# A change to a kernel

A Trainium2 kernel in Tile. Each change is traced through the code before it is run; then its result is given, and at the end why.

## The inputs

From the reference program:

~~~python
D_MODEL = 1024
BATCH = 1
SEQ = 1024
DEPTH = 1
DEC_BATCH = 8
DEC_SEQ = 4
PAST_LEN = 2048
PAGE_SIZE = 128
D_MIX = D_MODEL
D_CONV = D_MIX // 4
CONV_WIDTH = 31
H_HGRN = 4
DK_HGRN = 128
D_HGRN = D_MIX // 2
DV_HGRN = D_HGRN // H_HGRN
HGRN_CHUNK = 64
HEAD_DIM = 64
D_ATTN = D_MIX - D_CONV - D_HGRN
H_ATTN = D_ATTN // HEAD_DIM
KV_HEADS = 2
GROUP = H_ATTN // KV_HEADS
WINDOW = 128
ATTN_BLOCK = 128
NUM_BUCKETS = 32
MAX_DISTANCE = 128
D_FF = 4 * D_MODEL
N_MOD = 6
EPS = 1e-6
IN_SIZES = (D_CONV, D_CONV, H_HGRN * DK_HGRN, H_HGRN * DK_HGRN, D_HGRN, D_HGRN,
            D_ATTN, KV_HEADS * HEAD_DIM, KV_HEADS * HEAD_DIM)
IN_WIDTH = sum(IN_SIZES)
kernel_name = "hymba_conv_hgrn2_swa_adaln_step"
_drawn_inputs = setup_inputs
def setup_inputs(seed: int = 0) -> dict:
    key = jax.random.key(seed)
    ks = jax.random.split(key, 26)
    f32 = jnp.float32
    def nrm(k, shape, scale=1.0):
        return scale * jax.random.normal(k, shape, f32)
    w_buf = min(WINDOW, PAST_LEN)
    return {
        "x_prompt": nrm(ks[0], (BATCH, SEQ, D_MODEL)),
        "x_sample": nrm(ks[1], (DEC_BATCH, DEC_SEQ, D_MODEL)),
        "cache_conv": nrm(ks[2], (DEPTH, DEC_BATCH, CONV_WIDTH - 1, D_CONV), 0.5),
        "state_hgrn": nrm(ks[3], (DEPTH, DEC_BATCH, H_HGRN, DK_HGRN, DV_HGRN), 0.5),
        "cache_swa_k": nrm(ks[4], (DEPTH, DEC_BATCH, w_buf, KV_HEADS, HEAD_DIM)),
        "cache_swa_v": nrm(ks[5], (DEPTH, DEC_BATCH, w_buf, KV_HEADS, HEAD_DIM)),
        "c_prompt": nrm(ks[6], (BATCH, D_MODEL)),
        "c_sample": nrm(ks[7], (DEC_BATCH, D_MODEL)),
        "rel_bias": nrm(ks[8], (NUM_BUCKETS, H_ATTN), 0.5),
        "w_ada": nrm(ks[9], (DEPTH, D_MODEL, N_MOD * D_MODEL), 0.5 * D_MODEL ** -0.5),
        "b_ada": nrm(ks[10], (DEPTH, N_MOD * D_MODEL), 0.02),
        "norm_mix_g": 1 + nrm(ks[11], (DEPTH, D_MODEL), 0.05),
        "w_in": nrm(ks[12], (DEPTH, D_MODEL, IN_WIDTH), D_MODEL ** -0.5),
        "conv_w": nrm(ks[13], (DEPTH, CONV_WIDTH, D_CONV), CONV_WIDTH ** -0.5),
        "conv_b": nrm(ks[14], (DEPTH, D_CONV), 0.02),
        "conv_ln_g": 1 + nrm(ks[15], (DEPTH, D_CONV), 0.05),
        "conv_ln_b": nrm(ks[16], (DEPTH, D_CONV), 0.02),
        "hgrn_lb": nrm(ks[17], (DEPTH, H_HGRN * DK_HGRN), 0.5),
        "hgrn_norm_g": 1 + nrm(ks[18], (DEPTH, DV_HGRN), 0.05),
        "attn_sinks": nrm(ks[19], (DEPTH, H_ATTN), 0.5),
        "w_out": nrm(ks[20], (DEPTH, D_MIX, D_MODEL), D_MIX ** -0.5),
        "norm_mlp_g": 1 + nrm(ks[21], (DEPTH, D_MODEL), 0.05),
        "w_up": nrm(ks[22], (DEPTH, D_MODEL, D_FF), D_MODEL ** -0.5),
        "w_down": nrm(ks[23], (DEPTH, D_FF, D_MODEL), D_FF ** -0.5),
        "final_g": 1 + nrm(ks[24], (D_MODEL,), 0.05),
    }
def setup_inputs(seed=0):
    import zlib
    import numpy as np
    out = dict(_drawn_inputs(seed))
    spreads = {}
    factors = {'rel_bias': 16.349,
     'conv_b': 8.0,
     'conv_ln_g': 8.0,
     'conv_ln_b': 44.129,
     'hgrn_norm_g': 8.0,
     'attn_sinks': 64.0,
     'norm_mlp_g': 4.067}
    for name, (base, spread) in spreads.items():
        noise = np.random.default_rng([zlib.crc32(name.encode()), seed]).standard_normal(out[name].shape)
        drawn = base * np.exp(spread * noise) if base else spread * noise
        out[name] = __import__('jax').numpy.asarray(drawn.astype(out[name].dtype))
    for name, factor in factors.items():
        out[name] = (out[name] * factor).astype(out[name].dtype)
    return out
~~~

## The kernel

This version passes the check below. Parts that the changes do not touch are left out, as marked.

~~~python
from contextlib import ExitStack
import numpy as np
import concourse.bass as bass
import concourse.tile as tile
from concourse import mybir
from concourse.masks import make_identity
from concourse._compat import with_exitstack
F32 = mybir.dt.float32
F32R = mybir.dt.float32r
U8 = mybir.dt.uint8
AF = mybir.ActivationFunctionType
ALU = mybir.AluOpType
AX = mybir.AxisListType
PSUM = bass.MemoryType.PSUM
DRAM = bass.MemoryType.DRAM
P = 128
D = 1024
KD = D // P
NP = 1024
NB = 8
NI = 4
NS = NB * NI
T = NP + NS
CW = 352
NCH = T // CW
SP = NP - 2 * CW
FF = 4096
CONV = 31
EPS = 1e-6
NEG = -1e30
NC = 9
LW = 383
TZ = 32 * 384
# ... lines 34 to 39 left out
):
    nc = tc.nc
    pool = lambda st, **k: st.enter_context(tc.tile_pool(**k))
# ... lines 43 to 60 left out
    tt = nc.vector.tensor_tensor
    vcopy = nc.vector.tensor_copy
    scopy = nc.scalar.copy
    act = nc.scalar.activation
    def psum(src, tag, shape):
        n = int(np.prod(shape[1:]))
        v = src.tile([P, 512], F32, tag=tag, name="ps" + tag)[: shape[0], :n]
        return v.rearrange("p (a b) -> p a b", b=shape[2]) if len(shape) == 3 else v
# ... lines 69 to 71 left out
    def bc3(ap, n):
        return ap.unsqueeze(2).to_broadcast([ap.shape[0], ap.shape[1], n])
    def bcm(ap, n):
        return ap.unsqueeze(1).to_broadcast([ap.shape[0], n, ap.shape[1]])
    def v3(ap, b):
        return ap.rearrange("p (a b) -> p a b", b=b)
    def W(n=T, p=P):
        return wpool.tile([P, T], F32, tag="W", name="W")[:p, :n]
    def H(n=516, p=P):
        return hp.tile([P, 516], F32, tag="H", name="H")[:p, :n]
    def S(n, p=P, tag=None):
        return sm.tile([P, n], F32, tag=tag or f"s{n}", name="s")[:p]
# ... lines 84 to 86 left out
    ident = cp.tile([P, P], F32, name="ident")
    make_identity(nc, ident)
    ones = cp.tile([P, P], F32, name="ones")
    nc.vector.memset(ones, 1.0)
    id32 = cp.tile([P, 32], F32, name="id32")
    for j in range(4):
        nc.vector.tensor_copy(id32[j * 32 : j * 32 + 32, :], ident[j * 32 : j * 32 + 32, j * 32 : j * 32 + 32])
    mhalf = cp.tile([P, 16], F32, name="mhalf")
    nc.vector.memset(mhalf, -0.5)
    big_m = big.tile([P, KD, T], F32, name="big_m")
    hh = big.tile([P, KD, T], F32R, name="hh")
    hl = big.tile([P, KD, T], F32R, name="hl")
    mod = cp.tile([P, 48, 9], F32, name="mod")
    s1 = cp.tile([P, KD, 9], F32, name="s1")
    s2 = cp.tile([P, KD, 9], F32, name="s2")
    xsp = dp.tile([P, KD, T], F32, name="xsp")
    def rms_rstd(rstd, ss, inv):
        nc.gpsimd.tensor_scalar(out=rstd, in0=ss, scalar1=inv, scalar2=EPS, op0=ALU.mult, op1=ALU.add)
        nc.gpsimd.tensor_tensor(out=rstd, in0=rstd, in1=mhalf[: rstd.shape[0], : rstd.shape[1]], op=ALU.pow)
    def ring(parts, n):
        raw = rp.tile([P, D], F32, tag="wr", name="wr")
        v = v3(raw, n)
        for lo, hi, src in parts:
            load(v[:, :, lo:hi], src)
        wh = rp.tile([P, D], F32R, tag="wh", name="wh")
        wl = rp.tile([P, D], F32R, tag="wl", name="wl")
        scopy(wh, raw)
        tt(out=wl, in0=raw, in1=wh.bitcast(F32), op=ALU.subtract)
        return v3(wh, n), v3(wl, n)
    wcol = lambda w, n0, n1: w[0, :, n0:n1].rearrange("(k p) n -> p k n", p=P)
    def gemm(pt, wh, wl, order, rhs, c, first=True, last=True):
        for i, k in enumerate(order):
            a, b = rhs(k, c)
            mm(pt, lhsT=wh[:, k, :], rhs=a, start=(first and i == 0), stop=False)
            mm(pt, lhsT=wh[:, k, :], rhs=b, start=False, stop=False)
            mm(pt, lhsT=wl[:, k, :], rhs=a, start=False, stop=(last and i == len(order) - 1))
        return pt
    def hrhs(k, c):
        return hh[:, k, c * CW : (c + 1) * CW], hl[:, k, c * CW : (c + 1) * CW]
    vT = cp.tile([P, 89], F32, name="vT")
    bT = cp.tile([P, 48], F32, name="bT")
    cT = cp.tile([P, KD, 32], F32, name="cT")
    half = cp.tile([P, 5], F32, name="half")
    vec = lambda nm, i=0: vT[:, vo[nm] + i : vo[nm] + i + 1]
    nc.gpsimd.memset(cT, 0.0)
    pc = pso([P, KD, 9])
    for k in range(KD):
        tr(pc[:, k, :], cst[:, k * P : (k + 1) * P], ident[:9, :9])
    cth = v3(H(KD * 9), 9)
    act(cth, pc, AF.Tanh, scale=0.5)
    ts(out=cth, in0=cth, scalar1=0.5, scalar2=0.5, op0=ALU.mult, op1=ALU.add)
    tt(out=cT[:, :, 0:9], in0=cth, in1=pc, op=ALU.mult)
    fold = cp.tile([P, 9], F32, name="fold")
    brow = H(P, 48)
    vrow = H(P, 89)
    snk = cp.tile([P, 4], F32, name="snk")
    snr = cp.tile([P, 1], F32, name="snr")
    tabl = cp.tile([33, 4], F32, name="tabl")
    nc.vector.memset(tabl, 1.0)
    oneh = H(384, 33)
    masks = cp.tile([P, 5, 32], U8, name="masks")
    mraw = H(160)
    vo = {}
    def small_loads():
        load(fold, c_fold)
        load(brow, b_ada[0].rearrange("(a p) -> a p", p=P))
        yield
        r = 0
        for nm, src, n in (("nmix", norm_mix_g, 8), ("nmlp", norm_mlp_g, 8), ("cb", conv_b, 2), ("lg", conv_ln_g, 2),
                           ("lb", conv_ln_b, 2), ("hg", hgrn_norm_g, 1), ("hlb", hgrn_lb, 4)):
            load(vrow[r : r + n, :], src[0].rearrange("(a p) -> a p", p=P))
            vo[nm] = r
            r += n
            yield
        for ct in range(2):
            load(vrow[r : r + CONV, :], conv_w[0, :, ct * P : (ct + 1) * P])
            vo[f"cw{ct}"] = r
            r += CONV
            yield
        load(tabl[0:32, :], rel_bias)
        load(oneh, c_onehot)
        yield
        load(snk, sinks[0:1, :].to_broadcast([P, 4]))
        for h in range(4):
            load(snr[h * 32 : h * 32 + 32, :], sinks[0:1, h : h + 1].to_broadcast([32, 1]))
            yield
        load(mraw, c_mask.rearrange("p a b -> p (a b)"))
        yield
    hlg = lambda ct: half[:, ct : ct + 1]
    hlb = lambda ct: half[:, 2 + ct : 3 + ct]
    hhg = half[:, 4:5]
    def ada_units(b, early=False):
        st = {}
        def unit(q):
            if q == 0:
                st["p"] = (pso if early and b >= 4 else psa)([P, 512])
            pa, pm = st["p"][:, 0:256], v3(st["p"][:, 256:274], 9)
            if q < 2:
                raw = v3(W(D) if early else rp.tile([P, D], F32, tag="wr", name="wr"), 256)
                load(raw, w_ada[0, q * 512 : (q + 1) * 512, b * 256 : (b + 1) * 256].rearrange("(k p) n -> p k n", p=P))
                for k in range(4):
                    mm(pa[k * 32 : k * 32 + 32, :], lhsT=cT[:, q * 4 + k, :], rhs=raw[:, k, :], start=(q == 0), stop=(q == 1))
                if q == 1:
                    st["m"] = H(256)
                    scopy(st["m"], pa)
                    if not early:
                        unit(2)
            else:
                for i in range(2):
                    mm(pm[:, i, :], lhsT=st["m"][:, i * P : (i + 1) * P], rhs=fold, start=True, stop=True)
                tt(out=mod[:, b * 2 : b * 2 + 2, :], in0=pm, in1=bc3(bT[:, b * 2 : b * 2 + 2], 9), op=ALU.add)
        return [lambda q=q: unit(q) for q in range(3 if early else 2)]
    xts, dgs = {}, {}
    VT = lambda: vp.tile([P, NC, P], F32, tag="V", name="V", bufs=3)
    def x_load(t):
        n = P if t < 8 else NS
        xts[t] = VT().rearrange("p a b -> p (a b)")[:n, :D] if t < 3 else W(D, n)
        load(xts[t], x_prompt[0, t * P : (t + 1) * P, :] if t < 8 else x_sample.rearrange("b i d -> (b i) d"))
    def x_tile(t):
        n = P if t < 8 else NS
        xt = xts[t]
        ss, rs = S(1, n, "xss"), S(1, n, "xrs")
        act(hh[:n, t % 2 * 4 : t % 2 * 4 + 4, 2 * CW : 2 * CW + 256], v3(xt, 256), AF.Square, accum_out=ss)
        rms_rstd(rs, ss, 1.0 / D)
        dgs[t] = sm.tile([P, P], F32, tag="xdg", name="xdg", bufs=4)[:n, :n]
        nc.gpsimd.tensor_scalar(out=dgs[t], in0=ident[:n, :n], scalar1=rs, scalar2=None, op0=ALU.mult)
        for g in range(2):
            px = pso([P, 4, n])
            for k in range(4):
                kk = g * 4 + k
                tr(px[:, k, :], xt[:, kk * P : (kk + 1) * P], ident[:n, :n])
            vcopy(big_m[:, g * 4 : g * 4 + 4, t * P : t * P + n], px)
    def rstd_bc(c):
        pb = pso([P, CW])
        lo, hi = c * CW, (c + 1) * CW
        for t in range(NC):
            a, b = max(lo, t * P), min(hi, t * P + P)
            if a < b:
                dg = dgs[t]
                mm(pb[:, a - lo : b - lo], lhsT=ones[: dg.shape[0], :], rhs=dg[:, a - t * P : b - t * P], start=True, stop=True)
        return pb
    def mod_sample(sv, pb, s, sh, ks, eng=None):
        t2 = (eng or nc.vector).tensor_tensor
        t2(out=sv, in0=big_m[:, ks, NP:T], in1=bcm(pb[:, SP:CW], sv.shape[1]), op=ALU.mult)
        sv4 = sv.rearrange("p k (b i) -> p k b i", i=NI)
        b4 = lambda v: v[:, ks, 1:9].unsqueeze(3).to_broadcast([P, sv.shape[1], NB, NI])
        t2(out=sv4, in0=sv4, in1=b4(s), op=ALU.mult)
        t2(out=sv4, in0=sv4, in1=b4(sh), op=ALU.add)
        def split():
            scopy(hh[:, ks, NP:T], sv)
            t2(out=hl[:, ks, NP:T], in0=sv, in1=hh[:, ks, NP:T].bitcast(F32), op=ALU.subtract)
        return split
    def modulate(c, pb, s, sh, tmp, sv, k0=0, k1=KD, xh={}, eng=None):
        n = CW if c < NCH - 1 else SP
        a = slice(c * CW, c * CW + n)
        if c == NCH - 1:
            split = mod_sample(sv, pb, s, mod[:, sh : sh + KD, :], slice(k0, k1), eng)
        v0 = {}
        for k in range(k0, k1 + 1):
            if k < k1:
                v0[k] = tmp()
                if k in xh:
                    if k % 2:
                        ts(out=v0[k][:, :n], in0=xh[k][:, a], scalar1=s[:, k, 0:1], scalar2=mod[:, sh + k, 0:1], op0=ALU.mult, op1=ALU.add)
                    else:
                        act(v0[k][:, :n], xh[k][:, a], AF.Identity, scale=s[:, k, 0:1], bias=mod[:, sh + k, 0:1])
                    scopy(hh[:, k, a], v0[k][:, :n])
                else:
                    stt(out=v0[k][:, :n], in0=big_m[:, k, a], scalar=s[:, k, 0:1], in1=pb[:, :n], op0=ALU.mult, op1=ALU.mult)
                    act(hh[:, k, a], v0[k][:, :n], AF.Identity, bias=mod[:, sh + k, 0:1])
            if k > k0:
                v, hi, lo = v0[k - 1][:, :n], hh[:, k - 1, a].bitcast(F32), hl[:, k - 1, a]
                if k - 1 in xh:
                    tt(out=lo, in0=v, in1=hi, op=ALU.subtract)
                else:
                    stt(out=lo, in0=v, scalar=mod[:, sh + k - 1, 0:1], in1=hi, op0=ALU.add, op1=ALU.subtract)
        if c == NCH - 1:
            split()
    def s1_part(i):
        a = slice(2 * i, 2 * i + 2)
        stt(out=s1[:, a, :], in0=mod[:, 8 + 2 * i : 10 + 2 * i, :], scalar=1.0,
            in1=bc3(vT[:, vo["nmix"] + 2 * i : vo["nmix"] + 2 * i + 2], 9), op0=ALU.add, op1=ALU.mult)
    tz = dp.tile([1, 4 * TZ + P], F32, name="tz")
    bias = v3(W(D), 256)
    def make_bias():
        pz = pso([P, 384])
        trow = v3(H(P, 33), 32)
        vcopy(trow, bc3(tabl, 32))
        for h in range(4):
            mm(pz[h * 32 : h * 32 + 32, :], lhsT=trow[:, h, :], rhs=oneh, start=True, stop=True)
        zb = H(384)
        scopy(zb, pz)
        store(tz[0, 0 : 4 * TZ].rearrange("(p s) -> p s", s=384), zb)
        for a in range(4):
            o = 127 - 32 * a
            load(bias[a * 32 : a * 32 + 32], tz[0, o : o + 4 * TZ].rearrange("(h x) -> h x", x=TZ)[:, 0 : 32 * LW]
                 .rearrange("h (r s) -> r h s", s=LW)[:, :, 0:256])
    done = set()
    K8 = list(range(KD))
    def proj_units(parts, evac, key=None):
        st = {}
        def unit(c):
            if c == 0 and "w" not in st:
                pre()
            evac(c, gemm(psg([P, CW]), *st["w"], K8, hrhs, c))
            if c == NCH - 1 and key:
                done.add(key)
        def pre():
            st["w"] = ring([(lo, hi, wcol(w_in, n0, n0 + hi - lo)) for lo, hi, n0 in parts], P)
        def quarters(c):
            pt = (psg if c == 0 else pso)([P, CW])
            for p in range(4):
                gemm(pt, *st["w"], K8[2 * p : 2 * p + 2], hrhs, c, first=p == 0, last=p == 3)
                if p < 3:
                    yield
            evac(c, pt)
        return [lambda c=c: unit(c) for c in range(NCH)] + [pre, quarters]
    def lazy(f):
        box = []
        def get():
            if not box:
                box.append(f())
            return box[0]
        return get
    def copy_to(get):
        def f(c, ps):
            scopy(get()[:, c * CW : (c + 1) * CW], ps)
        return f
    qA, qB = big_m[:, 6, :], big_m[:, 7, :]
    kT = lazy(W)
    u_k = proj_units([(0, P, 2816)], copy_to(kT), "k")
    vaf = lazy(W)
    u_v = proj_units([(0, P, 2944)], copy_to(vaf), "va")
    u_qA = proj_units([(0, 64, 2560), (64, 128, 2688)], copy_to(lambda: qA), "qA")
    u_qB = proj_units([(0, 64, 2624), (64, 128, 2752)], copy_to(lambda: qB), "qB")
    conv_g = [lazy(W) for _ in range(2)]
    conv_a = [lambda: big_m[:, 4, :], lambda: big_m[:, 5, :]]
    conv_s = [vp.tile([P, NB, 34], F32, name=f"as{ct}") for ct in range(2)]
    def evac_gate(ct):
        def f(c, ps):
            v = conv_g[ct]()[:, c * CW : (c + 1) * CW]
            act(v, ps, AF.Tanh, scale=0.5)
            ts(out=v, in0=v, scalar1=0.5, scalar2=0.5, op0=ALU.mult, op1=ALU.add)
        return f
    def evac_val(ct):
        def f(c, ps):
            ap, sg, asm = conv_a[ct](), conv_g[ct](), conv_s[ct]
            n = CW if c < NCH - 1 else SP
            if c == 0:
                nc.gpsimd.memset(ap[:, 0:30], 0.0)
            tt(out=ap[:, 30 + c * CW : 30 + c * CW + n], in0=ps[:, :n], in1=sg[:, c * CW : c * CW + n], op=ALU.mult)
            if c == NCH - 1:
                tt(out=asm[:, :, 30:34], in0=v3(ps[:, SP:CW], NI), in1=v3(sg[:, NP:T], NI), op=ALU.mult)
        return f
    u_cg = [proj_units([(0, P, 256 + ct * P)], evac_gate(ct)) for ct in range(2)]
    u_cv = [proj_units([(0, P, ct * P)], evac_val(ct), f"conv{ct}") for ct in range(2)]
    qs = vp.tile([P, 4, NS], F32, name="qs")
    ks = vp.tile([P, 4, NS], F32, name="ks")
    fs = vp.tile([P, 4, NS], F32, name="fs")
    vsm = vp.tile([NS, 4, P], F32, name="vsm")
    Va = VT()
    hd = [dict(Q=lazy(W), K=lazy(W), f=lazy(W), vf=lazy(W)) for _ in range(4)]
    def evac_f(h):
        sc = lambda v: v[:, h : h + 1]
        def f_(c, ps):
            f, K = hd[h]["f"](), hd[h]["K"]()
            n = CW if c < NCH - 1 else SP
            a = slice(c * CW, c * CW + n)
            act(f[:, c * CW : (c + 1) * CW], ps, AF.Tanh, scale=0.5)
            ts(out=K[:, a], in0=f[:, a], scalar1=sc(lbN), scalar2=sc(lbC), op0=ALU.mult, op1=ALU.add)
            if c == NCH - 1:
                ts(out=ks[:, h, :], in0=f[:, NP:T], scalar1=sc(lbN), scalar2=sc(lbC), op0=ALU.mult, op1=ALU.add)
                ts(out=fs[:, h, :], in0=f[:, NP:T], scalar1=sc(lbB), scalar2=sc(lbA), op0=ALU.mult, op1=ALU.add)
            ts(out=f[:, a], in0=f[:, a], scalar1=sc(lbB), scalar2=sc(lbA), op0=ALU.mult, op1=ALU.add)
        return f_
    def evac_q(h):
        def f_(c, ps):
            n = CW if c < NCH - 1 else SP
            scopy(hd[h]["Q"]()[:, c * CW : c * CW + n], ps[:, :n])
            if c == NCH - 1:
                scopy(qs[:, h, :], ps[:, SP:CW])
        return f_
    def evac_g(h):
        def f_(c, ps):
            assert h == 3 or ("op", h) in done
            done.add(("gs", h))
            n = CW if c < NCH - 1 else SP
            parts = [("op", 0, n)] + ([("os", SP, CW)] if c == NCH - 1 else [])
            for key, lo, hi in parts:
                v = big_m[:, 2 + h, c * CW + lo : c * CW + hi]
                late = (key, h) in done
                t = H(CW)[:, : hi - lo] if late else v
# ... lines 379 to 387 left out
    def need(*keys):
        while not all(k in done for k in keys):
            yield
    def values(V, vf):
        for g in range(3):
            tg = range(g * 4, min(g * 4 + 4, NC))
            n = P if g < 2 else NS
            pvt = pso([n, len(tg), P])
            for i, t in enumerate(tg):
                tr(pvt[:, i, :], vf[:, t * P : t * P + n], ident)
            (vcopy if g == 1 else scopy)(V[:n, g * 4 : g * 4 + len(tg), :], pvt)
    def s_conv_prep():
        for g in range(2):
# ... lines 401 to 414 left out
    def s_conv_taps(ct):
        yield from need(f"conv{ct}")
        ap, asm = conv_a[ct](), conv_s[ct]
        pr = big_m[:, ct, 0:NP]
        sa = v3(big_m[:, ct, NP:T], NI)
        w = lambda j: vec(f"cw{ct}", j)
        ts(out=pr, in0=ap[:, 0:NP], scalar1=w(0), scalar2=vec("cb", ct), op0=ALU.mult, op1=ALU.add)
# ... lines 422 to 440 left out
    def s_conv_ln():
        yield from need("taps0", "taps1")
        for t in range(NC):
# ... lines 444 to 446 left out
            for ct in range(2):
                tr(pl[:, ct * P : (ct + 1) * P], big_m[:, ct, sl], ident)
            st, ag, rs = S(6, n, "bst"), S(2, n, "bag"), S(1, n, "brs")
            nc.vector.bn_stats(out=st, in_=pl)
# ... lines 451 to 462 left out
            act(th, z, AF.Tanh)
            stt(out=big_m[:, 0:2, sl], in0=th, scalar=1.0, in1=z, op0=ALU.add, op1=ALU.mult)
            yield
        done.add("mix_a")
    Vh = [lazy(VT) for _ in range(4)]
    def s_values():
        for h in range(4):
            yield from need(("i", h))
            values(Vh[h](), hd[h]["vf"]())
            scopy(vsm[:, h, :], Vh[h]()[:NS, 8, :])
            done.add(("vs", h))
            yield
    def s_hgrn(h):
# ... lines 476 to 478 left out
        A = big_m[:, 2 + h, :NP] if h < 3 else W(NP)
# ... lines 480 to 482 left out
        def level():
            pl = pso([P, 8, 32])
            for c in range(8):
                for j in range(4):
                    a = slice(c * P + j * 32, c * P + j * 32 + 32)
                    mm(pl[j * 32 : j * 32 + 32, c, :], lhsT=K[:, a], rhs=Q[:, a], start=True, stop=True)
            return pl
# ... lines 490 to 496 left out
        while m < P:
            n = NP // (2 * m)
            if m <= 16:
# ... lines 500 to 502 left out
                if m == 16:
                    evs += [lambda a=slice(j * 32, j * 32 + 32): vcopy(A3[a, :, a], Ab[a]) for j in range(4)]
            else:
                evs = []
                for g in range(2):
# ... lines 508 to 513 left out
                    for s in range(0, P, 2 * m):
                        evs.append(lambda s=s, g=g, pl=pl, m=m: scopy(A3[s : s + m, g * 4 : g * 4 + 4, s + m : s + 2 * m],
                                                                     pl[s : s + m, :, s + m : s + 2 * m]))
            pv = pm.rearrange("p (n two) -> p n two", two=2)
# ... lines 518 to 533 left out
        V = Vh[h]()
        S3 = v3(W(NP), P)
        KT = []
        for g in range(2):
            pk = pso([P, 4, P])
            for i in range(4):
                t0 = (g * 4 + i) * P
                tr(pk[:, i, :], K[:, t0 : t0 + P], ident)
            KT.append(v3(H(512), P))
            scopy(KT[g], pk)
        yield
        for g in range(2):
# ... lines 546 to 549 left out
            for i in range(4):
                c = g * 4 + i
                if c == 0:
                    vcopy(S3[:, 0, :], pkv[:, 0, :])
                else:
                    stt(out=S3[:, c, :], in0=S3[:, c - 1, :], scalar=pm[:, c : c + 1], in1=pkv[:, i, :], op0=ALU.mult, op1=ALU.add)
# ... lines 556 to 558 left out
        for g in range(2):
# ... lines 560 to 570 left out
            tt(out=ob, in0=po, in1=bc3(rs, P), op=ALU.mult)
            obs.append(ob)
            yield
        gfirst = ("gs", h) in done
        if gfirst:
            yield from need(("g", h))
        for g in range(2):
            pt = pso([P, 4 * P])
            for i in range(4):
                tr(pt[:, i * P : (i + 1) * P], obs[g][:, i, :], ident)
            v = big_m[:, 2 + h, g * 512 : (g + 1) * 512]
            if gfirst:
                stt(out=v, in0=pt, scalar=hhg, in1=v, op0=ALU.mult, op1=ALU.mult)
# ... lines 584 to 586 left out
    def s_hgrn_sample():
        yield from need(*[("vs", h) for h in range(4)])
        As = vp.tile([NS, 4, NS], F32, name="As")
        ps2 = vp.tile([P, 4, 16], F32, name="ps2")
        ps4 = vp.tile([P, 4, 8], F32, name="ps4")
        bdiag = vp.tile([NS, NB], F32, name="bdiag")
        load(bdiag, c_bdiag)
        def lev():
            pl = pso([NS, 4, NS])
            for h in range(4):
                mm(pl[:, h, :], lhsT=ks[:, h, :], rhs=qs[:, h, :], start=True, stop=True)
            return pl
# ... lines 599 to 612 left out
        osb = vp.tile([P, 4, NS], F32, name="osb")
# ... lines 614 to 619 left out
        for h in range(4):
# ... lines 621 to 623 left out
            for g in range(2):
                S0 = v3(H(512), P)
                load(S0, state_hgrn[0, g * 4 : g * 4 + 4, h].rearrange("b d v -> d b v"))
                S0s.append(S0)
                for i in range(4):
                    bs_ = slice((g * 4 + i) * NI, (g * 4 + i + 1) * NI)
                    mm(po[:, bs_], lhsT=S0[:, i, :], rhs=qs[:, h, bs_], start=False, stop=(g == 1 and i == 3))
            vcopy(osb[:, h, :], po)
            yield
            for g in range(2):
# ... lines 634 to 656 left out
        for h in range(4):
            v = big_m[:, 2 + h, NP:T]
            if ("g", h) in done:
                stt(out=v, in0=pf[:, h, :], scalar=hhg, in1=v, op0=ALU.mult, op1=ALU.mult)
# ... lines 661 to 663 left out
    def s_attn():
# ... lines 665 to 680 left out
        def score(c, kv):
# ... lines 682 to 686 left out
                   start=True, stop=True)
            sb = v3(H(), 258)
            nc.gpsimd.tensor_copy(sb[:, :, 256], snk[:, kv * 2 : kv * 2 + 2])
            stt(out=sb[:, :, s0:256], in0=psc[:, :, s0:256], scalar=0.125, in1=bias[:, kv * 2 : kv * 2 + 2, s0:256],
                op0=ALU.mult, op1=ALU.add)
            nm, den = S(2, P, "nm"), S(2, P, "den")
            nc.vector.tensor_reduce(out=nm, in_=sb[:, :, s0:257], axis=AX.X, op=ALU.max, negate=True)
            for pr in range(2):
                act(sb[:, pr, s0:257], sb[:, pr, s0:257], AF.Exp, bias=nm[:, pr : pr + 1], accum_out=den[:, pr : pr + 1])
            nc.vector.reciprocal(den, den)
            for pr in range(2):
                ts(out=sb[:, pr, s0:256], in0=sb[:, pr, s0:256], scalar1=den[:, pr : pr + 1], scalar2=None, op0=ALU.mult)
            return sb
        def trans(c, kv, sb):
            s0 = 0 if c else 128
            ppt = pso([P, 2, 256])
            for pr in range(2):
                for j in range(s0 // P, 2):
                    tr(ppt[:, pr, j * P : (j + 1) * P], sb[:, pr, j * P : (j + 1) * P], ident)
            pT = v3(H(512), 256)
            scopy(pT[:, :, s0:256], ppt[:, :, s0:256])
            return pT
        def pvm(c, kv, pT):
            j0 = 0 if c else 1
            pov = pso([P, P])
            for pr in range(2):
                for j in range(j0, 2):
                    mm(pov[pr * 64 : pr * 64 + 64, :], lhsT=Va[:, c - 1 + j, kv * 64 : kv * 64 + 64],
                       rhs=pT[:, pr, j * P : (j + 1) * P], start=(j == j0), stop=(j == 1))
            scopy(big_m[:, 6 + kv, c * P : (c + 1) * P], pov)
        us = [(c, kv) for c in range(8) for kv in range(2)]
        sbs, pts = {}, {}
        for i in range(len(us) + 2):
            if i >= 2:
                pvm(*us[i - 2], pts.pop(i - 2))
            if 1 <= i <= len(us):
                pts[i - 1] = trans(*us[i - 1], sbs.pop(i - 1))
            if i < len(us):
                sbs[i] = score(*us[i])
            yield
        done.add("attn")
    def s_attn_sample():
        yield from need("k", "va", "qA", "qB")
        kns = S(NS, P, "kns")
        vcopy(kns, kT()[:, NP:T])
        rep4 = vp.tile([4, 32], F32, name="rep4")
        load(rep4, c_rep)
        bmk = vp.tile([P, NB], F32, name="bmk")
        load(bmk, c_bmask)
        pbs = pso([P, 132])
        for h in range(4):
            mm(pbs[h * 32 : (h + 1) * 32, :], lhsT=rep4, rhs=bias[0:4, h, 0:132], start=True, stop=True)
        bs = vp.tile([P, 132], F32, name="bs")
        scopy(bs, pbs)
        qsm = vp.tile([P, 2, NS], F32, name="qsm")
        vcopy(qsm[:, 0, :], qA[:, NP:T])
        vcopy(qsm[:, 1, :], qB[:, NP:T])
        ssc = W()
        tt(out=v3(ssc[:, :NP], P), in0=bcm(bs[:, 0:128], NB), in1=bc3(bmk, P), op=ALU.add)
        tt(out=v3(ssc[:, NP:T], NI), in0=bcm(bs[:, 128:132], NB), in1=bc3(bmk, NI), op=ALU.add)
        for g in range(3):
            a = slice(g * 512, (g + 1) * 512) if g < 2 else slice(NP, T)
            if g < 2:
                kc = v3(H(512), P)
                load(kc, cache_k[0, g * 4 : g * 4 + 4].rearrange("b s k d -> s b (k d)"))
                pk = pso([P, 4 * P])
                for i in range(4):
                    tr(pk[:, i * P : (i + 1) * P], kc[:, i, :], ident)
                kg = H(512)
                scopy(kg, pk)
                yield
            else:
                kg = kns
            for kv in range(2):
                r = slice(kv * 64, kv * 64 + 64)
                pq = pso([P, a.stop - a.start])
                mm(pq[r, :], lhsT=qsm[r].rearrange("p a b -> p (a b)"), rhs=kg[r, :], start=True, stop=True)
                stt(out=ssc[r, a], in0=pq[r, :], scalar=0.125, in1=ssc[r, a], op0=ALU.mult, op1=ALU.add)
            yield
        nm, dn, ex, rc = (S(1, P, t) for t in ("snm", "sdn", "sex", "src"))
        nc.vector.reduce_max(out=nm, in_=ssc, axis=AX.X)
        ts(out=nm, in0=nm, scalar1=snr, scalar2=-1.0, op0=ALU.max, op1=ALU.mult)
        act(ssc, ssc, AF.Exp, bias=nm, accum_out=dn)
        act(ex, snr, AF.Exp, bias=nm)
        tt(out=dn, in0=dn, in1=ex, op=ALU.add)
        nc.vector.reciprocal(rc, dn)
        ts(out=ssc, in0=ssc, scalar1=rc, scalar2=None, op0=ALU.mult)
        yield
        osm = v3(vp.tile([P, 2 * NS], F32, name="osm"), NS)
        for g in range(3):
            n = 4 if g < 2 else 1
            if g < 2:
                vc = v3(H(512), P)
                load(vc, cache_v[0, g * 4 : g * 4 + 4].rearrange("b s k d -> s b (k d)"))
            pp = pso([P, n, P])
            w = P if g < 2 else NS
            for i in range(n):
                b = g * 4 + i
                tr(pp[:w, i, :], ssc[:, b * P : b * P + w], ident)
            pT = v3(H(n * P), P)
            scopy(pT[:w], pp[:w])
            yield
            pos = pso([P, 2, NS])
            for h in range(4):
                kv, pr = h // 2, h % 2
                d = slice(kv * 64, kv * 64 + 64)
                for i in range(n):
                    l = vc[:, i, d] if g < 2 else Va[:NS, 8, d]
                    mm(pos[pr * 64 : pr * 64 + 64, kv, :], lhsT=l, rhs=pT[:w, i, h * 32 : h * 32 + 32],
                       start=(i == 0), stop=(i == n - 1))
            if g == 0:
                vcopy(osm, pos)
            else:
                tt(out=osm, in0=osm, in1=pos, op=ALU.add)
            yield
        yield from need("attn")
        scopy(big_m[:, 6:8, NP:T], osm)
        done.add("attn_s")
    dense = []
    order = tc.manual_schedule(engines={mybir.EngineType.PE, mybir.EngineType.DVE, mybir.EngineType.Activation, mybir.EngineType.SP})
    with order:
        smalls = small_loads()
        rb = W()
        def rb_chunk(c):
            scopy(rb[:, c * CW : (c + 1) * CW], rstd_bc(c))
        next(smalls)
        for t in range(NC):
            x_load(t)
            next(smalls, None)
        for t in range(NC):
            x_tile(t)
            if t == 0:
                pv = pso([P, 48])
                tr(pv, brow, ident[:48, :48])
                scopy(bT, pv)
            if t in (3, 6):
                rb_chunk(t // 3 - 1)
        ada_e = []
        for p in range(4):
            a, b = ada_units(p, True), ada_units(p + 4, True)
            ada_e.append([a[0], a[1], b[0], a[2], b[1], b[2]])
        pv = pso([P, 89])
        tr(pv, vrow, ident[:89, :89])
        scopy(vT, pv)
        rb_chunk(2)
        xh = {k: VT().rearrange("p a b -> p (a b)")[:, :T] for k in range(3)}
        for c in range(NCH):
            for k in range(3):
                a = slice(c * CW, (c + 1) * CW)
                tt(out=xh[k][:, a], in0=big_m[:, k, a], in1=rb[:, a], op=ALU.mult)
        for i, u in enumerate(ada_e[0]):
            u()
            if i < 2:
                u_cg[i][NCH]()
        parts = [u[NCH + 1](c) for c in range(NCH) for u in u_cg]
        def mod_step(p, c):
            if c == 0:
                s1_part(p)
            modulate(c, rb[:, c * CW : (c + 1) * CW], s1, 0, lambda: H(CW),
                     v3(S(2 * NS), NS) if c == NCH - 1 else None, 2 * p, 2 * p + 2, xh, nc.gpsimd)
        mod_step(0, 0)
        mod_step(0, 1)
        for p in range(4):
            for c in range(NCH):
                for part in parts[2 * c : 2 * c + 2]:
                    next(part, None)
                if c == 1 and p < 3:
                    for u in ada_e[p + 1]:
                        u()
                if (p, c) < (3, 1):
                    mod_step(p + (c + 2) // 3, (c + 2) % 3)
            next(smalls, None)
        for _ in smalls:
            pass
        u_cv[0][NCH]()
        last_load = store(xsp[:, 4, :], big_m[:, 4, :])
    ctx.enter_context(tc.issue_after(last_load.ins))
    vcopy(masks, v3(mraw, 32))
    for k in (5, 0, 1, 6, 7, 2, 3):
        store(xsp[:, k, :], big_m[:, k, :])
    ts(out=half, in0=vT[:, vo["lg"] : vo["lg"] + 5], scalar1=0.5, scalar2=None, op0=ALU.mult)
    lb6 = cp.tile([P, 6, 4], F32, name="lb6")
    lbt, lbe, lbA, lbB, lbC, lbN = (lb6[:, i, :] for i in range(6))
    raw_lb = vT[:, vo["hlb"] : vo["hlb"] + 4]
    tt(out=lbt, in0=raw_lb, in1=raw_lb, op=ALU.subtract)
    act(lbe, lbt, AF.Exp)
    nc.vector.reciprocal(lbt, lbe)
    tt(out=lbe, in0=lbe, in1=lbt, op=ALU.mult)
    tt(out=lbt, in0=lbe, in1=lbe, op=ALU.subtract)
    ts(out=lbB, in0=lbt, scalar1=-0.5, scalar2=0.5, op0=ALU.mult, op1=ALU.add)
    tt(out=lbA, in0=lbt, in1=lbB, op=ALU.add)
    ts(out=lbC, in0=lbA, scalar1=-1.0, scalar2=1.0, op0=ALU.mult, op1=ALU.add)
    ts(out=lbN, in0=lbB, scalar1=-1.0, scalar2=None, op0=ALU.mult)
    for u in (u_cv[0], u_cv[1], u_k, u_v, u_qA, u_qB):
        dense += [(1.0, x) for x in u[:NCH]]
    for h in range(4):
        for u in (u_f[h], u_q[h], u_i[h]):
            dense += [(1.0, x) for x in u[:NCH]]
    for h in range(4):
        dense += [(1.0, x) for x in u_g[h][:NCH]]
    ada_l = [u for b in range(8, 24) for u in ada_units(b)]
    n_tail = 0
    n_early = len(ada_l) - n_tail
    slots = list(range(2, len(dense)))
    at = {}
    for i in range(n_early):
        at.setdefault(slots[int((i + 0.5) * len(slots) / n_early)], []).append(ada_l[i])
    plan = []
    for i, d in enumerate(dense):
        plan.append(d)
        plan += [(0.25, a) for a in at.get(i, [])]
    plan += [(0.25, a) for a in ada_l[n_early:]]
    def s_taps():
        yield from s_conv_taps(0)
        yield from s_conv_taps(1)
    streams = [[s_conv_prep(), 1.0, 0.0], [s_taps(), 1.25, 0.0], [s_attn(), 1.0, 0.0], [s_attn_sample(), 0.5, 0.0]]
    streams.append([s_values(), 1.0, 0.0])
    streams += [[s_hgrn(h), 1.0, 0.0] for h in range(4)]
    streams += [[s_conv_ln(), 1.0, 0.0], [s_hgrn_sample(), 1.0, 0.0]]
    def advance(w):
        for s in list(streams):
            s[2] += s[1] * w
            while s[2] >= 1.0:
                s[2] -= 1.0
                try:
                    next(s[0])
                except StopIteration:
                    streams.remove(s)
                    break
    for i, (w, fn) in enumerate(plan):
        fn()
        advance(w)
        if i == 10:
            make_bias()
    while streams:
        advance(1.0)
    KO = [6, 7, 0, 1, 2, 3, 4, 5]
    for c in range(NCH):
        a = slice(c * CW, (c + 1) * CW)
        for k in KO:
            scopy(hh[:, k, a], big_m[:, k, a])
            tt(out=hl[:, k, a], in0=big_m[:, k, a], in1=hh[:, k, a].bitcast(F32), op=ALU.subtract)
    for k in range(KD):
        load(big_m[:, k, :], xsp[:, k, :])
    p1.close()
    up = pool(ctx, name="up", bufs=6)
    us_ = pool(ctx, name="us", bufs=2)
    wp2 = ExitStack()
    np_ = pool(wp2, name="np_", bufs=2)
    nq_ = pool(wp2, name="nq_", bufs=1)
    stt(out=s2, in0=mod[:, 32:40, :], scalar=1.0, in1=bc3(vT[:, vo["nmlp"] : vo["nmlp"] + 8], 9), op0=ALU.add, op1=ALU.mult)
    def resid(n, c, ps, g0):
        w = CW if c < NCH - 1 else SP
        v = big_m[:, n, c * CW : c * CW + w]
        stt(out=v, in0=ps[:, :w], scalar=mod[:, g0 + n, 0:1], in1=v, op0=ALU.mult, op1=ALU.add)
        if c == NCH - 1:
            t4 = S(NS, P, "rs4")
            tt(out=v3(t4, NI), in0=v3(ps[:, SP:CW], NI), in1=bc3(mod[:, g0 + n, 1:9], NI), op=ALU.mult)
            v = big_m[:, n, NP:T]
            tt(out=v, in0=v, in1=t4, op=ALU.add)
    QB = CW // 4
    def norm2(acc, c):
        lo = c * CW
        pss = psg([QB, 4, 2])
        for i in range(4):
            mm(pss[:, i, :], lhsT=acc[:, i * QB : (i + 1) * QB], rhs=ones[:, 0:2], start=True, stop=True)
        ss, rs = S(4, QB, "nss"), S(4, QB, "nrs")
        vcopy(ss, pss[:, :, 0])
        rms_rstd(rs, ss, 1.0 / D)
        dg = v3(np_.tile([P, CW], F32, tag="nv", name="dg")[:QB], QB)
        tt(out=dg, in0=bcm(ident[:QB, :QB], 4), in1=bc3(rs, QB), op=ALU.mult)
        pb = psg([P, CW])
        mm(pb, lhsT=ones[:QB, :], rhs=dg.rearrange("p a b -> p (a b)"), start=True, stop=True)
        modulate(c, pb, s2, 24, lambda: np_.tile([P, CW], F32, tag="nv", name="nv"),
                 v3(nq_.tile([P, KD * NS], F32, tag="sv", name="sv"), NS) if c == NCH - 1 else None)
    acc = [nq_.tile([P, CW], F32, tag=f"acc{c}", name="acc") for c in range(NCH)]
    for n in range(KD):
        wh, wl = ring([(0, P, wcol(w_out, n * P, (n + 1) * P))], P)
        for c in range(NCH):
            resid(n, c, gemm(pso([P, CW]), wh, wl, KO, hrhs, c), 16)
            sl = slice(c * CW, (c + 1) * CW)
            if n == 0:
                act(acc[c], big_m[:, n, sl], AF.Square)
            else:
                tmp = np_.tile([P, CW], F32, tag="nsq", name="nsq")
                act(tmp, big_m[:, n, sl], AF.Square)
                tt(out=acc[c], in0=acc[c], in1=tmp, op=ALU.add)
            if n == KD - 1:
                norm2(acc[c], c)
    wp2.close()
    fp = pool(ctx, name="fp", bufs=1)
    fg = fp.tile([P, D], F32, name="fg")
    load(fg, final_g.rearrange("(o d) -> o d", o=1).to_broadcast([P, D]))
    G = 4
    NG = FF // P // G
    def up_unit(w, u, c):
        ps = gemm(pso([P, CW]), *w, K8, hrhs, c)
        sl = slice(c * CW, (c + 1) * CW)
        r = us_.tile([P, CW], F32, tag="ur", name="ur")
        v = us_.tile([P, CW], F32, tag="uv", name="uv")
        act(r, ps, AF.Relu)
        act(v, r, AF.Square)
        scopy(u[:, 0, sl], v)
        tt(out=u[:, 1, sl], in0=v, in1=u[:, 0, sl].bitcast(F32), op=ALU.subtract)
    def final_block(t):
# ... lines 992 to 995 left out
        for g in range(2):
            pt = pso([n, 512])
            for k in range(4):
                tr(pt[:, k * P : (k + 1) * P], big_m[:, g * 4 + k, sl], ident)
            jk = fp.tile([P, 512], F32, tag="fjk", name="fjk")
            act(jk[:n], pt, AF.Square, accum_out=ss[:, g : g + 1])
            pts.append(pt)
        nc.gpsimd.tensor_tensor(out=s_, in0=ss[:, 0:1], in1=ss[:, 1:2], op=ALU.add)
        rms_rstd(rs, s_, 1.0 / D)
        yo = fp.tile([P, D], F32, tag="yo", name="yo", bufs=2)
# ... lines 1006 to 1009 left out
    for g in range(NG):
        us, ws = [], []
        for i0 in range(0, G, 2):
            for i in (i0, i0 + 1):
                f = g * G + i
                ws.append(ring([(0, P, wcol(w_up, f * P, (f + 1) * P))], P))
                us.append(up.tile([P, 2, T], F32R, tag="u", name="u"))
            for c in range(NCH):
                for i in (i0, i0 + 1):
                    up_unit(ws[i], us[i], c)
        def urhs(k, c):
            sl = slice(c * CW, (c + 1) * CW)
            return us[k][:, 0, sl], us[k][:, 1, sl]
# ... lines 1023 to 1034 left out
def _bucket(n):
    n = np.maximum(n, 0)
    nf = np.maximum(n, 16).astype(np.float32)
    large = 16 + (np.log(nf / np.float32(16)) / np.float32(np.log(8.0)) * np.float32(16)).astype(np.int32)
    return np.where(n < 16, n, np.minimum(large, 31))
def _constants():
    s = np.arange(P)[:, None]
    s = s % 32
    t = np.arange(32)[None, :]
    mask = np.zeros((P, 5, 32), np.float32)
    for i in range(5):
        mask[:, i, :] = (((s >> i) ^ 1) == (t >> i)) & (((t >> i) & 1) == 1)
    onehot = np.zeros((33, 384), np.float32)
    for j in range(384):
# ... lines 1049 to 1051 left out
        else:
            onehot[32, j] = NEG
    fold = (np.arange(P)[:, None] % 32 == np.arange(9)[None]).astype(np.float32)
    rows = (np.arange(P) % 32) // 4
    bmask = np.where(rows[:, None] == np.arange(NB)[None], 0.0, NEG).astype(np.float32)
    bdiag = (np.arange(NS)[:, None] // NI == np.arange(NB)[None]).astype(np.float32)
    return dict(c_mask=mask, c_onehot=onehot, c_fold=fold, c_bmask=bmask, c_bdiag=bdiag,
                c_rep=np.tile(np.eye(4, dtype=np.float32), (1, 8)))
_INS = ["x_prompt", "x_sample", "cache_conv", "state_hgrn", "cache_swa_k", "cache_swa_v", "c_prompt", "c_sample",
# ... lines 1061 to 1063 left out
_OUTS = [(1, 1024, 1024), (8, 4, 1024), (1, 1, 30, 256), (1, 8, 30, 256), (1, 1, 4, 128, 128), (1, 8, 4, 128, 128),
         (1, 1, 128, 2, 64), (1, 8, 128, 2, 64), (1, 1, 128, 2, 64), (1, 8, 128, 2, 64)]
def kernel(**inputs):
# ... lines 1067 to 1071 left out
    for name in _INS:
        a = np.ascontiguousarray(every[name])
        arrays[f"in_{name}_dram"] = a
        args.append(nc.dram_tensor(f"in_{name}_dram", a.shape, mybir.dt.from_np(a.dtype), kind="ExternalInput").ap())
    for i, shape in enumerate(_OUTS):
        args.append(nc.dram_tensor(f"out_{i}_dram", shape, F32, kind="ExternalOutput").ap())
# ... lines 1078 to 1082 left out
~~~

## The check

Each version is built for the chip and then run in the instruction-level simulator with its race detector on. The run must end, and the outputs must be finite and agree with the reference within bounds. A version can fail by a data race, a semaphore race, a deadlock, NaN or inf, wrong values, a read of memory that it has not written, or a refusal by the build. The simulator fills memory that was never written with NaN and refuses most reads of bytes that still belong to an earlier tile. Tile gives a tile its slot at its first write; tiles of one tag take their slots in the order in which the code first writes them, while other ready work may be reordered; a deadlock over slots is found when the kernel is built.

## Change 1, to the kernel above

~~~diff
--- before.py
+++ after.py
@@ -215,7 +215,7 @@
             for k in range(4):
                 kk = g * 4 + k
                 tr(px[:, k, :], xt[:, kk * P : (kk + 1) * P], ident[:n, :n])
-            vcopy(big_m[:, g * 4 : g * 4 + 4, t * P : t * P + n], px)
+            (scopy if g == 0 and t % 2 else vcopy)(big_m[:, g * 4 : g * 4 + 4, t * P : t * P + n], px)
     def rstd_bc(c):
         pb = pso([P, CW])
         lo, hi = c * CW, (c + 1) * CW
@@ -809,7 +809,6 @@
         rb = W()
         def rb_chunk(c):
             scopy(rb[:, c * CW : (c + 1) * CW], rstd_bc(c))
-        next(smalls)
         for t in range(NC):
             x_load(t)
             next(smalls, None)
@@ -824,7 +823,7 @@
         ada_e = []
         for p in range(4):
             a, b = ada_units(p, True), ada_units(p + 4, True)
-            ada_e.append([a[0], a[1], b[0], a[2], b[1], b[2]])
+            ada_e.append([a[0], a[1], b[0], b[1], a[2], b[2]])
         pv = pso([P, 89])
         tr(pv, vrow, ident[:89, :89])
         scopy(vT, pv)
@@ -836,8 +835,8 @@
                 tt(out=xh[k][:, a], in0=big_m[:, k, a], in1=rb[:, a], op=ALU.mult)
         for i, u in enumerate(ada_e[0]):
             u()
-            if i < 2:
-                u_cg[i][NCH]()
+            if i in (2, 3):
+                u_cg[i - 2][NCH]()
         parts = [u[NCH + 1](c) for c in range(NCH) for u in u_cg]
         def mod_step(p, c):
             if c == 0:
@@ -850,8 +849,8 @@
             for c in range(NCH):
                 for part in parts[2 * c : 2 * c + 2]:
                     next(part, None)
-                if c == 1 and p < 3:
-                    for u in ada_e[p + 1]:
+                if c < 2 and p < 3:
+                    for u in ada_e[p + 1][4 * c : 4 * c + 4]:
                         u()
                 if (p, c) < (3, 1):
                     mod_step(p + (c + 2) // 3, (c + 2) % 3)
~~~

### Trace

1. Hunks in order.
 - Hunk 1: in `x_tile`, the evacuation of `px` (a `pso` bank) into `big_m[:, 0:4, t*P:...]` moves to ScalarE for odd `t`. Shapes are unchanged.
 - Hunk 2: the `next(smalls)` before the `x_load` loop goes. It touches `fold`, `brow`, `vrow` and every later small load.
 - Hunk 3: in each `ada_e` entry, `a[2]` and `b[1]` swap. It touches one psa tile, one pso tile, the "W" raws and the "H" copies `st["m"]`.
 - Hunk 4: the prefetch of the two `u_cg` rings moves from after units 0 and 1 to after units 2 and 3 (tags wr, wh, wl).
 - Hunk 5: `ada_e[p + 1]` is cut into `[0:4]` at c=0 and `[4:8]` at c=1.

2. Hunk 1. Is a ScalarE copy legal here? The source is fp32 PSUM and the destination is fp32 SBUF. The Trainium skill's PSUM page lets ScalarE read PSUM. For t=1 it writes columns 128 to 255 of rows k=0..3, while VectorE writes rows 4..7 from a different `px`, since `pso` is called once per g. Each bank has a single evacuating engine. Tile tracks the writes of `big_m` from either engine, so later `tt(out=xh[k][:, a], in0=big_m[:, k, a], ...)` waits on both. Closed.

3. Hunk 2. The question is which loads have been issued when each small tile is first read. The yields of `small_loads` counted by hand:
 - advance 1: `load(fold, c_fold)`, `load(brow, ...)`.
 - advances 2 to 8: the seven vectors nmix, nmlp, cb, lg, lb, hg, hlb. Their rows are 8+8+2+2+2+1+4 = 27, so rows 0 to 26 of `vrow`.
 - advance 9: `conv_w` for ct=0, rows 27 to 57, `vo["cw0"]` = 27.
 - advance 10: `conv_w` for ct=1, rows 58 to 88, `vo["cw1"]` = 58.
 - after that come `tabl`/`oneh`, the sinks and `mraw`.
 The total of rows is 27 + 31 + 31 = 89, which agrees with `vrow = H(P, 89)` and `vT` of 89 columns.

4. Advances executed before the transposes. Previously there was one before the loop plus one for each of the nine trips of `for t in range(NC)`, ten in all. Now only the nine trips remain. At t=0 the trip does advance 1, so `brow` is loaded before `tr(pv, brow, ident[:48, :48])` in the later `x_tile` loop. `fold` is also in place for `unit(2)`. At t=8 the trip does advance 9, which writes rows 27 to 57. The generator then rests at the yield after ct=0.

5. Is there another advance before `vrow` is read? The `x_tile` loop has none; the building of `ada_e` has none. The next lines are `pv = pso([P, 89])`, `tr(pv, vrow, ident[:89, :89])`, `scopy(vT, pv)`. The next `next(smalls, None)` stands at the end of the p=0 trip of the modulation loop, well after that transpose. So at the transpose rows 58 to 88 of `vrow` have no writer ahead of them in the code.

6. Could Tile place the ct=1 load first? Dependencies follow the order in which instructions are traced: the transpose is traced as a read of all 89 rows, and the later load is a write after that read. It must wait for the transpose. PE and SP are also under `tc.manual_schedule` there. No ordering makes the load precede the read.

7. Could the rows hold valid bytes from elsewhere? `vrow` is one "H" tile, `hp.tile([P, 516], ...)[:89, :128]`, whose only printed writers are the loads of `small_loads`. There is no memset on it. The bytes of partitions 58 to 88 in that slot are either never written, which the simulator fills with NaN, or leftover from an earlier tile. The transpose contracts over all 89 partitions, so this is a true read of them. This is a failure on every schedule.

8. Where would the data go? `vT` columns 58 to 88 are the weights of ct=1, read by `vec(f"cw{ct}", j)` in `s_conv_taps(1)`. `vT` is written once in the printed lines, so the late load of rows 58 to 88 never reaches it. `vo["cw1"]` itself is set by the late advance, so no missing key arises. If the transpose is run as a plain product with the identity, NaN times zero would spoil the other columns too, such as nmix in `s1_part`. Either way the bad read at the transpose comes first.

9. Hunk 3. Does `a[2]` after `b[1]` break anything? For p<4, block p uses `psa` and block p+4 uses `pso` through `early and b >= 4`, so their tiles differ. `a[1]` copies `pa` to `st["m"]`; `a[2]` reads that and writes columns 256 to 273 of its own tile, after the pa groups have stopped. `b[1]` writes another bank. Two "H" tiles are live together; the buffer count of `hp` is left out, so nothing is concluded about it.

10. Hunk 4. `pre` runs after units `b[0]` and `b[1]` of `ada_e[0]`, before `parts` is advanced. `st["w"]` is therefore set by the time `quarters` uses it. The early units take raws from `W(D)`, so they do not share tag wr. Closed.

11. Hunk 5. The entry has six items, so `[0:4]` gives a0, a1, b0, b1 and `[4:8]` gives a2, b2: none lost. `mod_step(p+1, 0)` first runs at c=1, after the second slice, so mod rows 2(p+1) and 8+2(p+1) are written. For p=2 the slices serve p+1=3, and p=3 is excluded. `b[0]` now holds its pso bank from c=0 into c=1, beside the quarter tiles of `parts`: from p=1, four quarter tiles (c=1 and c=2, two each) plus one, five in all. The old order at c=1 from p=1 also had four plus one, so the peak is unchanged; at c=1 of p=0 there are three. No new demand for slots.

12. Weighing: hunks 1, 3, 4 and 5 show no fault in the printed lines, with the slot count of `hp` unseen. Hunk 2 leaves the transpose of `vrow` reading 31 partitions that nothing has written, on every schedule. The forecast is a failed check at that read of unwritten memory; NaN in the convolution of the second channel tile would be its consequence.

Verdict before the run: it reads memory that it has not written, or goes out of bounds (chance of passing: 3 in 100).

### Result

The version produced NaN or inf.

~~~text
NonfiniteError: pso_364 has 3968 nan elements, 34.831460674157306%
~~~

## Trying a fix

Steps 4 and 5 found it. The 3968 NaN elements of `pso_364` are 128 × 31, and 34.83 percent makes the whole 128 × 89: the `pv` of `vrow`, with 31 columns bad. A tenth advance is needed before that transpose; placed after the `x_load` loop, it keeps the loads' earlier start.

~~~diff
--- before.py
+++ after.py
@@ -813,4 +813,5 @@
             x_load(t)
             next(smalls, None)
+        next(smalls)
         for t in range(NC):
             x_tile(t)
~~~

Nine trips and one further advance make ten, so rows 58 to 88 are loaded before `tr(pv, vrow, ident[:89, :89])`, and every later advance falls where it did in the passing kernel. No tile or yield is added. The failing version already built, which speaks against a slot deadlock, though its run may have stopped before a fault of the reordered units could show. The count closes exactly, so a pass is likely. Chance of passing: 93 in 100.

The patched version passed the check.

The passing run confirms that ten advances before the transpose of `vrow` suffice and that nothing behind the first fault fails the check; it was not run on a chip. The patch cures the fault: the load is traced before its reader, so Tile makes the transpose wait for it. It gives up only part of the removal in hunk 2, since a `next(smalls)` stands again, now after the `x_load` loop. Hunks 1, 3, 4 and 5 passed together, and none was tested alone.

## Why change 1 failed

The rule comes from the code: a generator's load counts for a reader only if the `next()` that issues it stands before that reader. In the passing kernel the `next(smalls)` ahead of the loop brought the advances to ten. A chip would be harmed too: by the code, the taps read through `vec(f"cw{ct}", j)` for ct=1 would hold whatever SBUF held (not run).

The trace in hindsight. Step 5 decided it, resting on the counts in steps 3 and 4; all three recount correctly.

The verdict expected a read of unwritten memory to be reported; the check reported the NaN that the transpose of `vrow` put into `pso_364`. That also settles step 7's choice between "never written" and "leftover from an earlier tile": all 128 × 31 elements were NaN, with which the simulator fills memory that was never written.

Step 8 asked whether "NaN times zero would spoil the other columns too": 31 of 89 columns were NaN, so in the simulator the others were not spoiled. Step 12's NaN in the convolution was not seen, since the message names the earlier `pso_364`.

Step 9 left the buffer count of `hp` open. The count is still not shown, but the patched version keeps the new order of `a[2]` and `b[1]` and passes, so that order causes no deadlock over slots.

Step 11's "No new demand for slots" holds for the `pso` banks only. Hunk 5 also keeps both copies `st["m"]` of tag "H" from c=0 into c=1, across `mod_step(p, 2)`, which takes two more "H" tiles for its `tmp()`. In the old order each `st["m"]` was used up before the next was made. The passing run shows that the slots suffice.

To carry over. When a change removes or moves a `next()` on a generator that issues loads in pieces, count the advances made before each reader and compare them with the last piece that the reader needs.
